# A change to a kernel

A Trainium2 kernel in raw Bass. Each change is traced through the code before it is run; then its result is given, and at the end why.

## The inputs

From the reference program:

~~~python
D_MODEL = 1024
BATCH = 1
SEQ = 512
DEPTH = 1
GRID_W = 64
CTX_LEN = 256
NORM_EPS = 1e-6
N_MOD = 6
NA_HEADS = 16
NA_HEAD_DIM = 64
NA_WIDTH = NA_HEADS * NA_HEAD_DIM
NA_KH = 8
NA_KW = 16
ROPE_BASE = 10000.0
SSD_WIDTH = 2 * D_MODEL
SSD_HEAD_DIM = 64
SSD_HEADS = SSD_WIDTH // SSD_HEAD_DIM
SSD_GROUPS = 4
SSD_STATE = 128
SSD_CONV = 5
SSD_CHUNK = 128
SSD_XBC = SSD_WIDTH + 2 * SSD_GROUPS * SSD_STATE
N_EXPERTS = 16
EXPERT_FF = 2048
EC_CAPACITY_FACTOR = 2
IN_COLS = 3 * NA_WIDTH + SSD_WIDTH + SSD_XBC + 2 * SSD_HEADS + 2 * D_MODEL
DEPTH_2 = 2
HEAD_DIM = 64
N_HEADS = D_MODEL // HEAD_DIM
N_HEADS_A = N_HEADS // 4
N_HEADS_B = N_HEADS // 4
N_HEADS_C = N_HEADS - N_HEADS_A - N_HEADS_B
WIDTH_A = N_HEADS_A * HEAD_DIM
WIDTH_B = N_HEADS_B * HEAD_DIM
WIDTH_C = N_HEADS_C * HEAD_DIM
DIFF_DIM = HEAD_DIM // 2
ROPE_THETA = 500000.0
ROPE_FRACTION = 4
Q_BLOCK = 128
MOBA_BLOCK = 256
MOBA_TOPK = 3
MOBA_Q_CHUNK = 32
SW_BLOCK = 128
CONV_WIDTH = 3
EPS = 1e-6
def setup_inputs(seed=0):
    out = dict(first_inputs(seed))
    for name, value in second_inputs(seed + 1).items():
        if name != "x":
            out[name + "_2"] = value
    return out
def setup_inputs(seed=0):
    import zlib
    import numpy as np
    out = dict(_drawn_inputs(seed))
    spreads = {}
    factors = {'norm_post_ffn': 7.358,
     'na_rpb': 8.0,
     'ssd_d_skip': 3.347,
     'g_mix_2': 3.477,
     'lambda_k1_2': 4.677,
     'lambda_q2_2': 3.232,
     'lambda_k2_2': 3.15,
     'g_diff_2': 5.768,
     'g_ffn_2': 3.087,
     'conv_b_2': 5.911,
     'g_final_2': 2.839}
    for name, (base, spread) in spreads.items():
        noise = np.random.default_rng([zlib.crc32(name.encode()), seed]).standard_normal(out[name].shape)
        drawn = base * np.exp(spread * noise) if base else spread * noise
        out[name] = jnp.asarray(drawn.astype(out[name].dtype))
    for name, factor in factors.items():
        out[name] = (out[name] * factor).astype(out[name].dtype)
    return out
~~~

## The kernel

This version passes the check below. Parts that the changes do not touch are left out, as marked.

~~~python
import itertools
import math
import numpy as np
import concourse.bass as bass
from concourse import mybir
from contextlib import ExitStack
F32 = mybir.dt.float32
I32 = mybir.dt.int32
ALU = mybir.AluOpType
ACT = mybir.ActivationFunctionType
AX = mybir.AxisListType
EPS = 1e-6
NEG = -1e30
MAGIC = 12582912.0
WSLOT = 2048
# ... lines 16 to 18 left out
    parts, at, n = [], {}, 0
# ... lines 20 to 22 left out
        at[name] = (n, n + a.shape[1])
# ... lines 24 to 26 left out
        at[group] = (sum(b - a for g, (a, b) in at.items() if len(g) == 1), n)
# ... lines 28 to 64 left out
        self.at, self.count, self.final = {}, {}, False
    def restart(self):
        self.count, self.final = {}, True
    def up(self, sem, *keys, by=1):
        v = self.count.get(id(sem), 0) + by
        self.count[id(sem)] = v
        for k in keys:
            assert self.at.setdefault(k, (sem, v)) == (sem, v), k
        return sem, by
    def now(self, sem, back=0):
        return sem, max(self.count.get(id(sem), 1) - back, 1)
# ... lines 76 to 94 left out
        free = [k for k in among or range(len(self.bufs)) if k not in self.held]
        k = min(free, key=lambda k: self.taken.get(k, k - 100))
        self.n += 1
        before, self.taken[k], self.user[k], self.place[key] = self.user.get(k), self.n, key, k
# ... lines 99 to 106 left out
    def of(self, key):
        return self.bufs[self.place.get(key, 0)]
# ... lines 109 to 136 left out
def idle(n):
    for _ in range(n):
        yield
def build(nc, A, out):
    ctx = ExitStack()
    with ctx:
# ... lines 143 to 145 left out
        def S(name):
            if name not in sems:
                sems[name] = ctx.enter_context(nc.semaphore(name))
            return sems[name]
        M = Marks()
        up, at, now, mark = M.up, M.get, M.now, M.mark
        def sb(a, n):
            return arena[:, a:a + n]
        def r3(ap, n):
            return ap.rearrange("p (a b) -> p a b", b=n)
        def bc(ap, n):
            return ap.unsqueeze(2).to_broadcast([ap.shape[0], ap.shape[1], n])
        def rep(ap, n):
            return ap.unsqueeze(1).to_broadcast([ap.shape[0], n, ap.shape[1]])
# ... lines 160 to 179 left out
        NW = 5
        WR = place(NW * WSLOT)
# ... lines 182 to 187 left out
        BASE = top[0]
# ... lines 189 to 193 left out
        PS = Pool([psum[:, 512 * i:512 * i + 512] for i in range(8)])
# ... lines 195 to 200 left out
        W = ring([WR[:, i * WSLOT:(i + 1) * WSLOT] for i in range(NW)])
        slots = list(range(NW))
        def sp_block(sp, key, nk, n, src):
            buf, before = W.take(key, slots)
# ... lines 205 to 207 left out
        def sp_cols(sp, nm, src, rows, c0, n, r0=0):
# ... lines 209 to 216 left out
        def open_bank(pe, key, pool):
            bank, before = PS.take(key, pool)
            if before:
                pe.wait_ge(*at("free", before))
            return bank
# ... lines 222 to 306 left out
        def act_tile_sums(act, nm, X, i, junk, halves=(0, 1)):
# ... lines 308 to 359 left out
        PB = BASE + 6144
# ... lines 361 to 369 left out
        one = lambda ap: ap.rearrange("a (n p) -> (a n) p", p=128)
# ... lines 371 to 405 left out
        def dve_ada_cols(dve, chunk, half, gain=None):
# ... lines 407 to 581 left out
        BF = r3(bufs(1, 3072)[0], 768)
# ... lines 583 to 642 left out
        def act_ada_rest(act):
            act_ssd_rows(act)
            yield from idle(5)
            before = None
            for chunk, half in ADA_REST[4:]:
# ... lines 648 to 654 left out
                before = ("gam", chunk, half)
# ... lines 656 to 829 left out
            dve.tensor_copy(ac3[:, :, 32:64], r3(b[:, 192:384], 32)).then_inc(*up(v, ("free", "ac"), ("ac",)))
# ... lines 831 to 878 left out
        def act_proj(act, g):
            def silu(i):
                prev = ("tx", g, i - 2, 4) if i > 1 else ("tx", g - 1, i + 2, 4)
                before = [("full", prev)] if g or i > 1 else []
                if g == 0 and i == 1:
                    before = [("full", ("BF", 3, 2))]
# ... lines 885 to 1416 left out
        def pool_rope(pool, key, tmp, cos):
            pool.wait_ge(*at("raw", key))
            pool.tensor_tensor(tmp[1], tmp[0], cos, ALU.mult).then_inc(*up(S("pool_rope"), ("cosd", key)))
        def dve_rope(dve, key, tmp, sin, half, dests, before=()):
            mask = [i + half if i < half else i - half if i < 2 * half else i for i in range(32)]
            v = S("dve_rope")
            dve.wait_ge(*at("raw", key))
            dve.stream_shuffle(tmp[2], tmp[0], mask).then_inc(*up(v))
            dve.wait_ge(*now(v))
            dve.tensor_tensor(tmp[2], tmp[2], sin, ALU.mult).then_inc(*up(v))
            dve.wait_ge(*now(v))
            dve.wait_ge(*at("cosd", key))
            for k in before:
                dve.wait_ge(*at(*k))
            for n, (d, part) in enumerate(dests):
                keys = [("roped", key)] if n == len(dests) - 1 else []
                dve.tensor_tensor(d, part(tmp[1]), part(tmp[2]), ALU.add).then_inc(*up(v, *keys))
# ... lines 1434 to 1464 left out
        DSLOT = o + 11264
# ... lines 1466 to 1469 left out
        nacos, nasin, near, edge = con("nacos"), con("nasin"), con("near"), con("edge")
# ... lines 1471 to 1477 left out
        class Near:
# ... lines 1479 to 1501 left out
            def values(self, u):
                V = nv2[u.n // 2]
                left = lambda j: lambda h: V[:, j, 64 * (4 * (u.n % 2) + 2 * u.r + h):64 * (4 * (u.n % 2) + 2 * u.r + h) + 64]
# ... lines 1505 to 1630 left out
        def dve_na_qk(dve, n, after=None):
# ... lines 1632 to 1662 left out
        GORDER = [("s", 0), ("s", 1), ("n", 0), ("n", 1)]
# ... lines 1664 to 1767 left out
        def pe_branch_quad(pe, p):
            (nm, nk), v = STAGES[p // 2], p % 2
            e = {"g": 0, "bs": 1, "bn": 3}[nm[0]]
            left, right = slice(0, 256), slice(256, 512)
# ... lines 1772 to 1798 left out
        def act_branches(act):
            for p in range(13):
                if p < 12:
                    (nm, nk), v = STAGES[p // 2], p % 2
                    act.wait_ge(*at("full", ("b1", p)))
                    if nm[0] == "g":
                        before = GORDER[GORDER.index(nm[1:]) - 1]
# ... lines 1806 to 1813 left out
                    act.activation(b_out(p)[:, 1, 0:256], PS.of(("b1", p))[:, 0:256], ACT.Copy, bias=0.0, scale=1.0).then_inc(
                        *up(S("act_pad"), ("free", ("b1", p)), ("bc", p)))
                if p and STAGES[(p - 1) // 2][0][0] == "g":
                    act.wait_ge(*at("b22", p - 1))
                    act.activation(b_out(p - 1), b_out(p - 1), ACT.Sigmoid, bias=0.0, scale=1.0).then_inc(*up(S("act_gate"), ("G2", p - 1)))
        def dve_branch_sums(dve, p):
            (nm, nk), v = STAGES[p // 2], S("dve_quad")
            parts = range(nk // 4)
            for k in range(nk // 2):
                dve.wait_ge(*at("wfull", (nm, k)))
# ... lines 1824 to 1827 left out
            for k in parts:
                dve.tensor_tensor(b_sum(p, 0, k), b_block(p, 0, 1, k), b_block(p, 0, 0, k), ALU.subtract).then_inc(*up(v))
            dve.wait_ge(*now(v))
            for k in parts:
                dve.tensor_tensor(b_sum(p, 1, k), b_block(p, 1, 1, k), b_sum(p, 0, k), ALU.subtract).then_inc(*up(v, *([("BT", p, 2)] if k == parts[-1] else [])))
            dve.wait_ge(*now(v))
            for k in parts:
                dve.tensor_tensor(b_sum(p, 2, k), b_block(p, 1, 0, k), b_sum(p, 1, k), ALU.subtract).then_inc(*up(v, *([("BT", p, 4)] if k == parts[-1] else [])))
            for k in parts:
                d = b_block(p, 0, 1, k)
                dve.tensor_tensor(d, b_block(p, 1, 1, k), d, ALU.subtract).then_inc(*up(v, *([("BT", p, 3)] if k == parts[-1] else [])))
        def dve_gate_sums(dve, t):
# ... lines 1840 to 1845 left out
            elif t == 1:
                dve.wait_ge(*at("BS", 0, 1))
                dve.tensor_tensor(s2, s1, a11, ALU.subtract).then_inc(*up(v, ("BS", 0, 2)))
            elif t == 2:
                dve.wait_ge(*at("full", (("g", "s", 0), 3)))
                dve.wait_ge(*at("BS", 0, 1))
                dve.tensor_tensor(a21, a11, a21, ALU.subtract).then_inc(*up(v, ("BS", 0, 3)))
            else:
                dve.wait_ge(*at("full", ("o2", "na", 7)))
                dve.wait_ge(*at("BS", 0, 2))
                dve.tensor_tensor(s4, a12, s2, ALU.subtract).then_inc(*up(v, ("BS", 0, 4)))
        Y_CUTS = ((0, 5), (5, 3))
        def dve_ssd_sums(dve, t):
# ... lines 1859 to 1862 left out
            if t == 0:
# ... lines 1864 to 1868 left out
                dve.tensor_tensor(s2, s1, a11, ALU.subtract).then_inc(*up(v, ("BS", 1, 2)))
            else:
                dve.wait_ge(*at("full", (("bs", 0), 3)))
                dve.wait_ge(*at("BS", 1, 2))
                dve.tensor_tensor(a21, a11, a21, ALU.subtract).then_inc(*up(v, ("BS", 1, 3)))
                for k in range(2):
                    dve.tensor_tensor(cut(s4, k), rows(1, 0, k), cut(s2, k), ALU.subtract).then_inc(*up(v, *([("BS", 1, 4)] if k else [])))
        def dve_near_sums(dve):
# ... lines 1877 to 1883 left out
            dve.tensor_tensor(s2, s1, a11, ALU.subtract).then_inc(*up(v, ("BS", 3, 2)))
            dve.tensor_tensor(a21, a11, a21, ALU.subtract).then_inc(*up(v, ("BS", 3, 3)))
            dve.wait_ge(*at("BS", 3, 2))
            dve.tensor_tensor(s4, a12, s2, ALU.subtract).then_inc(*up(v, ("BS", 3, 4)))
        def dve_branch_early(dve, p):
# ... lines 1889 to 1891 left out
            dve.tensor_tensor(b_out(p)[:, :, 0:256], r3(PS.of(key), 256), rep(b_out(p)[:, 1, 0:256], 2), ALU.add).then_inc(
                *up(S("dve_quad"), ("free", key), ("b11", p)))
        def dve_branch_late(dve, p):
            v, d = S("dve_quad"), b_out(p)
            near, far = d[:, 1, 0:256], d[:, 1, 256:512]
            four, seven = ("b45", p), ("b73", p)
            dve.wait_ge(*at("b11", p))
            dve.wait_ge(*at("full", seven))
            dve.tensor_tensor(far, PS.of(seven)[:, 0:256], near, ALU.add).then_inc(*up(v, ("b2", p)))
            dve.wait_ge(*at("full", four))
            dve.tensor_tensor(near, PS.of(four)[:, 256:512], near, ALU.add).then_inc(*up(v, ("b12", p)))
            dve.wait_ge(*at("b2", p))
            dve.tensor_tensor(d[:, :, 256:512], r3(PS.of(four), 256), rep(far, 2), ALU.add).then_inc(*up(v, ("free", four)))
            dve.wait_ge(*at("b12", p))
            dve.tensor_tensor(near, PS.of(seven)[:, 256:512], near, ALU.add).then_inc(*up(v, ("free", seven), ("b22", p)))
        def dve_branch_gated(dve, p):
# ... lines 1908 to 1910 left out
            dve.wait_ge(*at("b22", p))
# ... lines 1912 to 1933 left out
        X = r3(sb(BASE, 4096), 1024)
        HTm = r3(sb(SB + 11264, 4096), 512)
        HT2 = r3(sb(PB, 4096), 512)
# ... lines 1937 to 1944 left out
        def pe_out1_first(pe):
            banks = [open_bank(pe, (("wo1", h), 0), PALL) for h in range(2)]
            for a in (0, 6):
                for h in range(2):
                    for kt in range(a, min(a + 6, 8)):
                        if kt % 4 == 0:
                            pe.wait_ge(*at("wfull", (("wo1", h), kt // 4)))
# ... lines 1952 to 2038 left out
        ROPES = {"d": (tabs[2], tabs[3], 4), "b": (tabs[0], tabs[1], 8)}
# ... lines 2040 to 2083 left out
        def dve_lambdas(dve):
# ... lines 2085 to 2092 left out
            dve.tensor_tensor(lamv[:, 8:10], lamv[:, 6:8], lamv[:, 4:6], ALU.subtract).then_inc(*up(v))
# ... lines 2094 to 2150 left out
        def act_router(act):
            act.wait_ge(*at("logmax"))
            act.activation(aff, aff, ACT.Exp, bias=0.0, scale=1.0).then_inc(*up(S("act_router"), ("affe",)))
            for i in range(4):
                for hf_ in range(2):
                    act.wait_ge(*at("full", ("h2", i, hf_)))
                    act.activation(h2[:, i, hf_ * 512:hf_ * 512 + 512], PS.of(("h2", i, hf_)), ACT.Copy, bias=0.0, scale=1.0).then_inc(
                        *up(S("act_h2"), ("free", ("h2", i, hf_)), ("h2", i, hf_)))
        def dve_router(dve):
# ... lines 2160 to 2164 left out
            dve.tensor_tensor(r3(aff, 16), b, bc(sv16[:, 0:4], 16), ALU.subtract).then_inc(*up(v, ("free", "logits"), ("logmax",)))
# ... lines 2166 to 2172 left out
            for n in range(8):
                left = wrk[0:16, :] if n else PS.of("affT")[0:16, :]
                if n:
                    dve.wait_ge(*now(v))
                dve.max(m8[0:16, :], left).then_inc(*up(v))
                dve.wait_ge(*now(v))
                dve.match_replace(wrk[0:16, :], m8[0:16, :], left, -1.0).then_inc(*up(v, *([("taken",)] if n == 7 else [] if n else [("free", "affT")])))
# ... lines 2180 to 2225 left out
        def act_gather(act, m):
            key = ("xg", m, 1)
            act.wait_ge(*at("full", key))
            act.activation(xgb[:, 4:8, :], r3(PS.of(key), 128), ACT.Copy, bias=0.0, scale=1.0).then_inc(*up(S("act_xg"), ("free", key), ("xgs", m, 1)))
# ... lines 2230 to 2232 left out
            act.activation(PTm[m % 2], PS.of(("PT", m)), ACT.Copy, bias=0.0, scale=1.0).then_inc(*up(S("act_PT"), ("free", ("PT", m)), ("PTm", m)))
# ... lines 2234 to 2286 left out
        def act_X_back(act):
            for key in ((("e", 0, "u", 0), 0), (("e", 0, "u", 1), 0), (("d", 7, 0), 7)):
                act.wait_ge(*at("wfull" if key[0][0] == "d" else "wfree", key))
# ... lines 2290 to 2307 left out
        def sp_last_halves(sp):
            bufs = []
            for j in range(2):
                buf, before = W.take((("d", 7, j), 7), slots)
                sp.wait_ge(*at("wfree", before))
                bufs.append(r3(buf, 1024))
            for n in range(2):
                for j in range(2):
                    src = A["w_exp_down"][14 + j][1792:2048, HALF[n]].rearrange("(p k) n -> p k n", k=2)
                    if n:
                        sp.dma_start(bufs[j][:, :, HALF[1]], src).then_inc(*up(S(f"w_in{W.place[(('d', 7, j), 7)]}"), ("wfull", (("d", 7, j), 7)), by=16))
                    else:
                        sp.dma_start(bufs[j][:, :, HALF[0]], src).then_inc(*up(S("vec_in0" if j else "consts_in"), ("first_half", j), by=16))
        def pe_pair(pe, names, nkb, lhs, key):
            banks = [open_bank(pe, (key, n), PALL) for n in range(2)]
            for kb in range(nkb):
# ... lines 2324 to 2326 left out
                for j in range(2):
                    pe.wait_ge(*at("wfull", (names[j], kb)))
# ... lines 2329 to 2340 left out
        def pe_last_products(pe, banks, lhs):
            for n in range(2):
                for j in range(2):
                    pe.wait_ge(*(at("wfull", (("d", 7, j), 7)) if n else at("first_half", j)))
# ... lines 2345 to 2351 left out
        def pe_wide(pe, m, wn):
            banks = [open_bank(pe, (("hid", m, wn), c), PALL) for c in range(4)]
            for kt in range(8):
                for j in range(2):
                    pe.wait_ge(*at("wfull", (("e", m, wn, j), kt)))
# ... lines 2357 to 2396 left out
        def act_experts(act, m):
# ... lines 2398 to 2411 left out
            for n in range(1 if m == 7 else 2):
                key = (("yo", m), n)
                act.wait_ge(*at("full", key))
                act.activation(yob[:, n * 512:n * 512 + 512], PS.of(key), ACT.Copy, bias=0.0, scale=1.0).then_inc(
# ... lines 2416 to 2458 left out
        def act_moe_end(act):
            act.dma_start(gcon, gsrc).then_inc(*up(S("con_in"), ("gcon",), by=16))
            act.preload_act_table_set(LNEXP)
            for i in range(6):
# ... lines 2463 to 2466 left out
                if i > 1:
                    act_tile_cols(act, "r2", i - 2, 1, HT2, attn_scale(0), None)
# ... lines 2469 to 2471 left out
        def dve_moe_end(dve):
# ... lines 2473 to 2487 left out
            for i in range(4):
# ... lines 2489 to 2493 left out
                dve_tile_scaled(dve, "r2", i, 0, HT2, gmix2[:, 0:4])
# ... lines 2495 to 2498 left out
        o = PB + 4096
        sets2 = []
        for k in range(2):
            sets2.append((r3(sb(o, 1024), 512), r3(sb(o + 1024, 1024), 512), r3(sb(o + 2048, 1024), 256)))
# ... lines 2503 to 2505 left out
        tmp2 = [tuple(sb(o + 1536 * i + 512 * j, 512) for j in range(3)) for i in range(2)]; o += 3072
# ... lines 2507 to 2514 left out
        assert o <= DSLOT + 2 * WSLOT, o
        GROUPS = [(0, 256, 512, "d"), (768, 1024, 1280, "b"), (1536, 2048, 2560, "b"), (1792, 2304, 2816, "b")]
        o = PB + 4096
# ... lines 2518 to 2532 left out
        def sp_qk_2(sp, L, n):
            for nm, c0 in (("q2", GROUPS[n][0]), ("k2", GROUPS[n][1])):
                sp_cols(sp, (nm, L, n), A["w_in_2"][L], 1024, c0, 256)
                yield from idle(2)
        def sp_v_2(sp, L, n):
            sp_cols(sp, ("v2", L, n), A["w_in_2"][L], 1024, GROUPS[n][2], 256)
            yield from idle(4)
        def sp_proj_2(sp, L, n):
            yield from sp_qk_2(sp, L, n)
            yield from sp_v_2(sp, L, n)
        def rope2(L, n, r):
            return ("r2", L, n, r)
        def prev2(L, n, r):
            return rope2(L, n, r - 2) if r > 1 else rope2(L, n - 1, r + 2) if n else None
        def pe_qk_2(pe, L, n, pool):
            for r in range(4):
                nm, i = (("q2", "k2")[r // 2], L, n), r % 2
# ... lines 2550 to 2565 stand in the diff
                act.wait_ge(*at("full", key))
                if n > 1:
                    act.wait_ge(*at("full", ("o2", L, 2 * n - 3)))
                act.activation(sets2[n % 2][2][:, i, :], PS.of(key)[:, 0:256], ACT.Copy, bias=0.0, scale=1.0).then_inc(
                    *up(S("act_v"), ("free", key), ("V2", L, n, i)))
        def dve_v_2(dve, L, n, i):
            if i % 2 == 0:
                key = (("v2", L, n), i)
                dve.wait_ge(*at("full", key))
                if n > 1:
                    dve.wait_ge(*at("full", ("o2", L, 2 * n - 3)))
                dve.tensor_copy(sets2[n % 2][2][:, i, :], PS.of(key)[:, 0:256]).then_inc(*up(S("dve_v"), ("free", key), ("V2", L, n, i)))
        def act_qk_2(act, L, n):
            for r in range(4):
# ... lines 2580 to 2586 stand in the diff
        def dve_qk_2(dve, L, n):
            for r in range(4):
                if r:
# ... lines 2590 to 2606 stand in the diff
        def pe_first_2(pe, L, nm, v, tiles):
            for i in tiles:
                for h in range(2):
                    pe.wait_ge(*at("HT", nm, i, h))
                next(v)
            if tiles[-1] == 3:
                run(v)
                run(pe_qk_2(pe, L, 0, PALL))
        def pe_first_of_0(pe):
            v = pe_v_2(pe, 0, 0, PALL)
            for i in range(4):
                pe_tile_turn(pe, "r2", i, h2, (PALL, PALL))
                pe_first_2(pe, 0, "r2", v, (i,))
        def act_first_of_0(act):
            for i in range(4):
                act_v_2(act, 0, 0, i)
            run(act_qk_2(act, 0, 0))
        def dve_first_of_0(dve):
            for i in range(4):
                dve_v_2(dve, 0, 0, i)
            dve_pairs(dve)
            run(dve_qk_2(dve, 0, 0))
            dve_rope_2(dve, 0, 0, 3)
        class Causal:
# ... lines 2631 to 2634 left out
            def ready(self, u):
                return [("roped", rope2(self.id, u.n, t)) for t in (u.r, 2 + u.r)]
            def queries(self, u, a, z):
                return sets2[u.n % 2][0][a:z, u.r, 128 * u.qt:128 * u.qt + 128]
            def keys(self, u, a, z):
                return sets2[u.n % 2][1][a:z, u.r, 0:u.nk]
# ... lines 2641 to 2654 left out
            def values(self, u):
                V = sets2[u.n % 2][2]
                return [(lambda b, j=j: b[:, 128 * j:512], lambda h, j=j: V[:, j, 64 * (2 * u.r + h):64 * (2 * u.r + h) + 64],
                         lambda h, j=j: sb(PT2[u.pair % 2][h] + 512 * j, 512 - 128 * j)) for j in range(4)]
            def outs_before(self, p):
                return []
            def outs(self, p, b):
                return [(oT2[:, p, :], b)]
            def act_tables(self, act, i):
                pass
# ... lines 2665 to 2671 stand in the diff
                yield from idle(4)
        def pe_out_2(pe, L, pool):
            for j in (4, 5):
                pe.wait_ge(*at("oT2", L, j))
            for half in range(2):
                yield from pe_gemm(pe, ("wo", L, 0, half), 6, 512, range(4), lambda i, kt, w: oT2[:, kt, i * 128:(i + 1) * 128],
                                   lambda i, kt, w: w, pool, "pe_out2")
        def dve_out_2(dve, L):
            for half in range(2):
                for i in range(4):
# ... lines 2682 to 2685 left out
        def pe_last_out_2(pe, L):
            for j in (6, 7):
                pe.wait_ge(*at("oT2", L, j))
            for i in range(4):
                for half in range(2):
                    nm = ("wo", L, 6, half)
                    b = open_bank(pe, (nm, i), PALL)
                    if i == 0:
                        pe.wait_ge(*at("wfull", (nm, 0)))
                    for kt in range(2):
                        mm = pe.matmul(b, oT2[:, 6 + kt, i * 128:(i + 1) * 128], wt(nm, kt, 512), start=kt == 0, stop=kt == 1)
                    mm.then_inc(*up(S("pe_out2"), ("full", (nm, i)), *([("wfree", (nm, 0))] if i == 3 else [])))
# ... lines 2698 to 2700 left out
        def act_last_out_2(act, L):
            nm = ("f", L)
            for i in range(6):
                if i > 1:
                    act_tile_cols(act, nm, i - 2, 1, HT2, mlp_scale(L), None)
# ... lines 2706 to 2709 left out
        def dve_last_out_2(dve, L):
            nm = ("f", L)
            for i in range(6):
# ... lines 2713 to 2718 left out
                if i > 1:
                    dve_tile_cols(dve, nm, i - 2, 0, HT2, mlp_scale(L), None)
# ... lines 2721 to 2723 left out
        def sp_mlp(sp, L):
            Wu = A["w_up_2"][L]
            for s in range(11):
                for kg in range(2):
                    key = (("up", L, s), kg)
                    buf, before = W.take(key, slots)
                    if before:
                        sp.wait_ge(*at("wfree", before))
                    for v in range(2):
                        sp.dma_start(r3(buf, 512)[:, :, 256 * v:256 * v + 256],
                                     Wu[kg * 512:kg * 512 + 512, 2816 * v + 256 * s:2816 * v + 256 * s + 256].rearrange("(k p) n -> p k n", p=128)).then_inc(
                            *up(S(f"w_in{W.place[key]}"), ("wfull", key) if v else ("whalf", key), by=16))
# ... lines 2736 to 2746 left out
        def d_block(L, d, q, h, half):
            return r3(W.of((("dn", L, d), q)), 1024)[:, h, HALF[half]]
        def d_act(d, kt, far):
            i = d + 2 * far
# ... lines 2751 to 2755 left out
        def pe_down_product(pe, L, d, k, q):
# ... lines 2757 to 2763 left out
            if k == 1:
                pe.wait_ge(*at("wfull", (("dn", L, d), q)))
# ... lines 2766 to 2776 left out
        def pe_down(pe, L, d, between=lambda q: None):
# ... lines 2778 to 2800 left out
        def pe_up_quad(pe, L, p):
            s, v = QUADS[p]
            left, right = slice(0, 256), slice(256, 512)
            b = open_bank(pe, ("u1", L, p), PALL)
            pe.wait_ge(*at("wfull", (("up", L, s), 0)))
            pe_up_product(pe, L, p, 1, b[:, left], ("full", ("u1", L, p)))
            b = open_bank(pe, ("u26", L, p), PALL)
            pe.wait_ge(*at("wfull", (("up", L, s), 1)))
# ... lines 2809 to 2822 left out
        def pe_up_first(pe, L):
            nm = ("up", L, 0)
            banks = [open_bank(pe, (nm, i), PALL) for i in range(4)]
            for t in range(2):
                for i in range(4):
                    if t == 0 and 0 < i < 3:
                        pe_tile_turn(pe, ("f", L), i + 1, xnb, (PALL, PALL))
                    for kt in range(8):
                        if i == 0 and kt % 4 == 0:
                            if t == 0:
                                pe.wait_ge(*at("wfull", (nm, kt // 4)))
# ... lines 2834 to 2846 left out
        def act_mlp(act, L):
            for n in range(4):
# ... lines 2849 to 2852 left out
                act.activation(pads3[n][:, 2:514], PS.of(key), ACT.Copy, bias=0.0, scale=1.0).then_inc(*up(S("act_pad"), ("free", key), ("pad3", L, n)))
                if n > 1:
                    act_gate(act, L, n - 2)
            for p, (s, v) in enumerate(QUADS):
# ... lines 2857 to 2859 left out
                act.activation(pads3[b % 4][:, 2:258], PS.of(("u1", L, p))[:, 0:256], ACT.Copy, bias=0.0, scale=1.0).then_inc(
# ... lines 2861 to 2864 left out
        def act_down_copy(act, L, d):
# ... lines 2866 to 2869 left out
            act.activation(ht, PS.of(key), ACT.Copy, bias=0.0, scale=1.0).then_inc(*up(S("act_pad"), ("free", key), ("d1", L, d)))
# ... lines 2871 to 2887 left out
        def pool_tap(pool, L, n):
# ... lines 2889 to 2892 left out
            pool.tensor_scalar(accs3[n % 4], pads3[n % 4][:, 0:512], w3(L, 0, ti_of(s, i)), None, ALU.mult).then_inc(*up(S("pool_acc"), ("acc3", L, n)))
        def dve_mlp(dve, L):
# ... lines 2895 to 2901 left out
            near, far = [HT2[:, 4 * k:4 * k + 4, 0:256] for k in range(2)], [HT2[:, 4 * k:4 * k + 4, 256:512] for k in range(2)]
            dve.tensor_tensor(QS[0], far[0], far[1], ALU.add).then_inc(*up(v))
            dve.wait_ge(*now(v))
            dve.tensor_tensor(QS[1], QS[0], near[0], ALU.subtract).then_inc(*up(v))
            dve.wait_ge(*now(v))
            dve.tensor_tensor(QS[2], near[1], QS[1], ALU.subtract).then_inc(*up(v, ("QS", L, 2)))
            for k in (5, 7, 6, 4):
                dve_quad_sum(dve, L, 0, k)
            for n in range(4):
                if n == 3:
                    dve.wait_ge(*at("full", (("up", L, 0), 3)))
                    dve.tensor_tensor(far[0], near[0], far[0], ALU.subtract).then_inc(*up(v, ("QS", L, 3)))
# ... lines 2914 to 2930 left out
        def dve_quad_early(dve, L, p):
# ... lines 2932 to 2934 left out
            dve.tensor_tensor(q_pads(p, 2, 258), r3(PS.of(key), 256), rep(pads3[q_unit(p, 1) % 4][:, 2:258], 2), ALU.add).then_inc(
                *up(S("dve_quad"), ("free", key), ("c11", L, p)))
        def dve_quad_late(dve, L, p):
            v, pad = S("dve_quad"), pads3[q_unit(p, 1) % 4]
            near, far = pad[:, 2:258], pad[:, 258:514]
            four, seven = ("u45", L, p), ("u73", L, p)
            dve.wait_ge(*at("c11", L, p))
            dve.wait_ge(*at("full", seven))
            dve.tensor_tensor(far, PS.of(seven)[:, 0:256], near, ALU.add).then_inc(*up(v, ("c2", L, p)))
            dve.wait_ge(*at("full", four))
            dve.tensor_tensor(near, PS.of(four)[:, 256:512], near, ALU.add).then_inc(*up(v, ("c1", L, p)))
            dve.wait_ge(*at("c2", L, p))
            dve.tensor_tensor(q_pads(p, 258, 514), r3(PS.of(four), 256), rep(far, 2), ALU.add).then_inc(*up(v, ("free", four)))
            dve.wait_ge(*at("c1", L, p))
            dve.tensor_tensor(near, PS.of(seven)[:, 256:512], near, ALU.add).then_inc(*up(v, ("free", seven), ("c22", L, p)))
        def dve_quad_sum(dve, L, p, k):
            s, v = QUADS[p]
            nm, q, d = ("up", L, s), QT[p % 2], S("dve_quad")
            left = [r3(W.of((nm, h)), 512)[:, :, 256 * v:256 * v + 128] for h in range(2)]
            right = [r3(W.of((nm, h)), 512)[:, :, 256 * v + 128:256 * v + 256] for h in range(2)]
            q1, q2, q3, q4 = (q[:, 4 * t:4 * t + 4, :] for t in range(4))
            if k == 5:
                for h in range(2):
                    dve.wait_ge(*at("wfull", (nm, h)))
                if p > 1:
                    dve.wait_ge(*at("full", ("u73", L, p - 2)))
                dve.tensor_tensor(q1, right[0], left[0], ALU.subtract).then_inc(*up(d, ("Q", L, p, 5)))
            elif k == 7:
                dve.tensor_tensor(q3, right[1], right[0], ALU.subtract).then_inc(*up(d, ("Q", L, p, 7)))
            elif k == 6:
                dve.wait_ge(*at("Q", L, p, 5))
                dve.tensor_tensor(q2, right[1], q1, ALU.subtract).then_inc(*up(d, ("Q", L, p, 6)))
            else:
                dve.wait_ge(*at("Q", L, p, 6))
                dve.tensor_tensor(q4, left[1], q2, ALU.subtract).then_inc(*up(d, ("Q", L, p, 4)))
# ... lines 2970 to 2982 left out
        def dve_down_sums(dve, L, d, q):
            v, g = S("dve_quad"), 11 * d + q
            b11, b12, b21, b22 = (d_block(L, d, q, h, half) for h in range(2) for half in range(2))
# ... lines 2986 to 2988 left out
            dve.wait_ge(*at("wfull", (("dn", L, d), q)))
# ... lines 2990 to 2996 left out
            dve.tensor_tensor(t1, b12, b11, ALU.subtract).then_inc(*up(v))
            dve.tensor_tensor(s1, a21, a22, ALU.add).then_inc(*up(v, ("DS1", L, d, q)))
            dve.tensor_tensor(b12, b22, b12, ALU.subtract).then_inc(*up(v))
            dve.wait_ge(*at("DS1", L, d, q))
            dve.tensor_tensor(t2, b22, t1, ALU.subtract).then_inc(*up(v, ("DT2", L, d, q)))
            dve.tensor_tensor(s2, s1, a11, ALU.subtract).then_inc(*up(v, ("DS2", L, d, q)))
            dve.tensor_tensor(a21, a11, a21, ALU.subtract).then_inc(*up(v))
            dve.wait_ge(*at("DT2", L, d, q))
            dve.tensor_tensor(t4, b21, t2, ALU.subtract).then_inc(*up(v))
            dve.wait_ge(*at("DS2", L, d, q))
            dve.tensor_tensor(s4, a12, s2, ALU.subtract).then_inc(*up(v, ("DS", L, d, q)))
        def dve_down_out(dve, L, d, nm):
            v, near, far = S("dve_X"), X[:, d, :], X[:, d + 2, :]
            p1, p2, p3, p4, p5, p6, p7 = (("dp", L, d, k) for k in range(1, 8))
            dve.wait_ge(*at("d1", L, d))
            dve.tensor_tensor(near[:, 0:512], ht, near[:, 0:512], ALU.add).then_inc(*up(v))
            dve.wait_ge(*at("full", p2))
            dve.wait_ge(*now(v))
            dve.tensor_tensor(near[:, 0:512], PS.of(p2), near[:, 0:512], ALU.add).then_inc(*up(v, ("free", p2), ("X", nm, d, 0)))
            dve.wait_ge(*at("full", p6))
            dve.tensor_tensor(ht, PS.of(p6), ht, ALU.add).then_inc(*up(v, ("free", p6), ("d16", L, d)))
            dve.wait_ge(*at("full", p5))
            dve.tensor_tensor(near[:, 512:1024], PS.of(p5), near[:, 512:1024], ALU.add).then_inc(*up(v, ("dn1", L, d)))
            dve.tensor_tensor(far[:, 512:1024], PS.of(p5), far[:, 512:1024], ALU.add).then_inc(*up(v, ("free", p5), ("df1", L, d)))
            dve.wait_ge(*at("dn1", L, d))
            dve.tensor_tensor(near[:, 512:1024], ht, near[:, 512:1024], ALU.add).then_inc(*up(v, ("dn2", L, d)))
            dve.tensor_tensor(far[:, 0:512], ht, far[:, 0:512], ALU.add).then_inc(*up(v, ("df0", L, d)))
            dve.wait_ge(*at("full", p3))
            dve.wait_ge(*at("dn2", L, d))
            dve.tensor_tensor(near[:, 512:1024], PS.of(p3), near[:, 512:1024], ALU.add).then_inc(*up(v, ("free", p3), ("X", nm, d, 1)))
            dve.wait_ge(*at("df1", L, d))
            dve.tensor_tensor(far[:, 512:1024], ht, far[:, 512:1024], ALU.add).then_inc(*up(v, ("dout", L, d)))
            dve.wait_ge(*at("full", p4))
            dve.wait_ge(*at("df0", L, d))
            dve.tensor_tensor(far[:, 0:512], PS.of(p4), far[:, 0:512], ALU.add).then_inc(*up(v, ("free", p4), ("df2", L, d)))
            dve.wait_ge(*at("full", p7))
            dve.wait_ge(*at("df2", L, d))
            dve.tensor_tensor(far[:, 0:512], PS.of(p7), far[:, 0:512], ALU.add).then_inc(*up(v, ("X", nm, d + 2, 0)))
            dve.wait_ge(*at("dout", L, d))
            dve.tensor_tensor(far[:, 512:1024], PS.of(p7), far[:, 512:1024], ALU.add).then_inc(*up(v, ("free", p7), ("X", nm, d + 2, 1)))
# ... lines 3037 to 3056 left out
        def act_between(act):
# ... lines 3058 to 3063 left out
            for i in (0, 2):
                act_tile_cols(act, nm, i, 1, HT2, attn_scale(1), None)
# ... lines 3066 to 3069 left out
            act_tile_cols(act, nm, 1, 1, HT2, attn_scale(1), None)
            act_tile_cols(act, nm, 3, 1, HT2, attn_scale(1), None)
            act_v_2(act, 1, 0, 1)
            act_v_2(act, 1, 0, 3)
            run(act_qk_2(act, 1, 0))
        def dve_between(dve):
# ... lines 3076 to 3081 left out
            dve_tile_cols(dve, nm, 0, 0, HT2, attn_scale(1), None)
            dve_down_sums(dve, 0, 1, 7)
            dve_tile_cols(dve, nm, 2, 0, HT2, attn_scale(1), None)
# ... lines 3085 to 3089 left out
            dve_v_2(dve, 1, 0, 0)
            dve_tile_cols(dve, nm, 1, 0, HT2, attn_scale(1), None)
            dve_v_2(dve, 1, 0, 2)
            dve_tile_cols(dve, nm, 3, 0, HT2, attn_scale(1), None)
            run(dve_qk_2(dve, 1, 0))
            dve_rope_2(dve, 1, 0, 3)
# ... lines 3096 to 3127 left out
        def sp_program(sp):
            slots[:] = range(NW)
            sp_start(sp)
            weave(sp_bc(sp), sp_ada_rest(sp), 1)
            weave(sp_proj(sp, 0), sp_dt(sp), 0.5, 1.0)
            for g in range(3):
                run(sp_proj(sp, g + 1))
            for part in (sp_na_qk(sp, 0), sp_na_qk(sp, 1), sp_na_v(sp, 0), sp_na_v(sp, 1), sp_na_qk(sp, 2), sp_na_qk(sp, 3)):
                run(part)
            sp_branch_ssd(sp)
            sp_branch_na(sp)
            sp_out1(sp)
# ... lines 3140 to 3152 stand in the diff
            pe_start(pe)
            weave(pe_bc(pe), pe_ada_rest(pe), 1)
            banks = PALL[:]
            proj = pe_proj(pe, 0, banks)
            weave(take(proj, 5), pe_dt(pe), 0.5, 1.0)
            banks[:] = PG1
            filler = chain(proj, *[pe_proj(pe, g, PG1) for g in (1, 2, 3)], pe_na_qk(pe, 0, PG1), pe_na_qk(pe, 1, PG1))
            pace(chain(*[pe_chunks(pe, g, PA1) for g in range(4)]), filler, PLAN0, False)
            V0 = pe_na_v(pe, 0, PG)
            pace(pe_att_2(pe, NEAR, PA), chain(filler, take(V0, 2), pe_finish_last(pe, PG), V0, pe_na_v(pe, 1, PG), pe_na_qk(pe, 2, PG), pe_na_qk(pe, 3, PG), pe_branch_ssd(pe, PG)), PLAN1)
# ... lines 3163 to 3171 left out
            for L in range(2):
# ... lines 3173 to 3176 left out
                pace(pe_att_2(pe, CAUSAL[L], PA), chain(*[pe_proj_2(pe, L, n, PG) for n in (1, 2, 3)], pe_out_2(pe, L, PG)), PLAN2)
# ... lines 3178 to 3181 left out
        def act_program(act):
# ... lines 3183 to 3203 left out
            for L in range(2):
# ... lines 3205 to 3208 left out
                pace(act_att_2(act, CAUSAL[L]), chain(*[act_proj_2(act, L, n) for n in (1, 2, 3)]), PLAN2)
# ... lines 3210 to 3212 left out
        def dve_program(dve):
# ... lines 3214 to 3225 left out
            pace(dve_att_2(dve, NEAR), chain(filler, take(V0, 2), idle(2), V0, dve_na_v(dve, 1), dve_na_qk(dve, 2), dve_na_qk(dve, 3, 2), dve_branch_ssd(dve)), PLAN1)
# ... lines 3227 to 3286 left out
    consts, at = shape_constants()
# ... lines 3288 to 3298 left out
~~~

## The check

Each version is built for the chip and then run in the instruction-level simulator with its race detector on. The run must end, and the outputs must be finite and agree with the reference within bounds. A version can fail by a data race, a semaphore race, a deadlock, NaN or inf, wrong values, a read of memory that it has not written, or a refusal by the build. The simulator fills memory that was never written with NaN and refuses most reads of bytes that still belong to an earlier tile. The race detector takes semaphore waits and drains, with what follows from them, as order. Queue order serves between TensorE's matmuls and transposes, except in the row-tile case below; on another engine it does not order a compute instruction's write after an earlier compute instruction's read, whatever the distance. It also counts as data races, when nothing orders them, two engines on one PSUM bank and 32-partition quadrant, reads included; two matmuls from different row tiles of one tiling mode into one bank and quadrant; and two Pool instructions in which different Q7 cores both read or both write the same 16 partitions, the cores being counted from each operand's start partition. A wait on an engine's compute instruction covers its earlier compute instructions. Most reads of SBUF or PSUM bytes last written under another tensor's name are refused, padding included.

## Change 1, to the kernel above

~~~diff
--- before.py
+++ after.py
@@ -2550,16 +2550,98 @@
                 mm = pe_rope_proj(pe, nm, i, HT2, rope2(L, n, r), pool)
                 mm.then_inc(*up(S("pe_qk"), ("full", (rope2(L, n, r), "raw")), *([("wfree", (nm, 0))] if i else [])))
                 yield
+        QKS = [r3(sb(DSLOT + 2 * WSLOT + 1024 * t, 1024), 256) for t in range(4)]
+        QKT = [r3(WR[:, 4 * WSLOT + 512 * t:4 * WSLOT + 512 * t + 512], 128) for t in range(3)]
+        RAW = [r3(sb(PB + 4096 + 6144 + 3072 + 6656, 3072), 1536)[:, :, 0:512], r3(WR[:, 3 * WSLOT:3 * WSLOT + 1024], 512)]
+        def qk_block(L, n, x, h, right):
+            return r3(W.of(((("q2", "k2")[x], L, n), 0)), 256)[:, 4 * h:4 * h + 4, 128 * right:128 * right + 128]
+        def pe_qk_product(pe, L, n, x, k, b, *keys):
+            w = {1: qk_block(L, n, x, 0, 0), 2: qk_block(L, n, x, 1, 0), 3: qk_block(L, n, x, 1, 1), 4: QKT[2], 5: QKT[0], 6: QKT[1], 7: qk_block(L, n, x, 0, 1)}[k]
+            r = {1: HT2[:, 0:4, 0:256], 2: HT2[:, 4:8, 0:256], 3: QKS[2], 4: HT2[:, 4:8, 256:512], 5: QKS[0], 6: QKS[1], 7: QKS[3]}[k]
+            for kt in range(4):
+                mm = pe.matmul(b, w[:, kt, :], r[:, kt, :], start=kt == 0, stop=kt == 3)
+            if keys:
+                mm.then_inc(*up(S("pe_qk"), *keys))
+        def pe_qk_pairs(pe, L, n, pool):
+            left, right = slice(0, 256), slice(256, 512)
+            for x in range(2):
+                nm, u = (("q2", "k2")[x], L, n), (L, n, x)
+                b = open_bank(pe, ("k1", u), pool)
+                pe.wait_ge(*at("wfull", (nm, 0)))
+                pe_qk_product(pe, L, n, x, 1, b[:, left], ("full", ("k1", u)))
+                b = open_bank(pe, ("k26", u), pool)
+                pe_qk_product(pe, L, n, x, 2, b[:, left])
+                pe.wait_ge(*at("KT", u, 6))
+                pe.wait_ge(*at("KS", L, 2))
+                pe_qk_product(pe, L, n, x, 6, b[:, right], ("full", ("k26", u)))
+                yield
+                b = open_bank(pe, ("k45", u), pool)
+                pe.wait_ge(*at("KT", u, 4))
+                pe_qk_product(pe, L, n, x, 4, b[:, left])
+                pe_qk_product(pe, L, n, x, 5, b[:, right], ("full", ("k45", u)))
+                b = open_bank(pe, ("k73", u), pool)
+                pe.wait_ge(*at("KT", u, 7))
+                pe.wait_ge(*at("KS", L, 4))
+                pe_qk_product(pe, L, n, x, 7, b[:, left])
+                pe_qk_product(pe, L, n, x, 3, b[:, right], ("full", ("k73", u)), ("wfree", (nm, 0)))
+                yield
+        def pool_qk_sums(pool, L, n, x):
+            nm, u, v = (("q2", "k2")[x], L, n), (L, n, x), S("pool_acc")
+            (b11, b12), (b21, b22) = [[qk_block(L, n, x, h, right) for right in range(2)] for h in range(2)]
+            pool.wait_ge(*at("wfull", (nm, 0)))
+            if (n, x) != (1, 0):
+                pool.wait_ge(*at("full", ("k45", (L, n, 0) if x else (L, n - 1, 1))))
+            pool.tensor_tensor(QKT[0], b12, b11, ALU.subtract).then_inc(*up(v))
+            pool.wait_ge(*now(v))
+            pool.tensor_tensor(QKT[1], b22, QKT[0], ALU.subtract).then_inc(*up(v, ("KT", u, 6)))
+            pool.wait_ge(*now(v))
+            pool.tensor_tensor(QKT[2], b21, QKT[1], ALU.subtract).then_inc(*up(v, ("KT", u, 4)))
+            pool.tensor_tensor(b12, b22, b12, ALU.subtract).then_inc(*up(v, ("KT", u, 7)))
+        def dve_token_sums_2(dve, L):
+            v = S("dve_quad")
+            near, far = [HT2[:, 4 * k:4 * k + 4, 0:256] for k in range(2)], [HT2[:, 4 * k:4 * k + 4, 256:512] for k in range(2)]
+            dve.tensor_tensor(QKS[0], far[0], far[1], ALU.add).then_inc(*up(v, ("KS", L, 1)))
+            dve.wait_ge(*at("KS", L, 1))
+            dve.tensor_tensor(QKS[1], QKS[0], near[0], ALU.subtract).then_inc(*up(v, ("KS", L, 2)))
+            dve.tensor_tensor(QKS[3], near[0], far[0], ALU.subtract).then_inc(*up(v))
+            dve.wait_ge(*at("KS", L, 2))
+            dve.tensor_tensor(QKS[2], near[1], QKS[1], ALU.subtract).then_inc(*up(v, ("KS", L, 4)))
+        def dve_qk_early(dve, L, n, x):
+            u, v, d = (L, n, x), S("dve_quad"), RAW[x]
+            dve.wait_ge(*at("full", ("k26", u)))
+            dve.wait_ge(*at("kc1", u))
+            dve.tensor_tensor(d[:, :, 0:256], r3(PS.of(("k26", u)), 256), rep(d[:, 1, 0:256], 2), ALU.add).then_inc(*up(v, ("free", ("k26", u)), ("k6", u)))
+        def act_qk_copy(act, L, n, x):
+            u = (L, n, x)
+            act.wait_ge(*at("full", ("k1", u)))
+            for r in (2 * x, 2 * x + 1) if n > 1 else (2, 3):
+                act.wait_ge(*at("roped", rope2(L, max(n - 1, 0), r)))
+            act.activation(RAW[x][:, 1, 0:256], PS.of(("k1", u))[:, 0:256], ACT.Copy, bias=0.0, scale=1.0).then_inc(*up(S("act_raw"), ("free", ("k1", u)), ("kc1", u)))
+        def dve_qk_late(dve, L, n, x):
+            u, v, d = (L, n, x), S("dve_quad"), RAW[x]
+            near, far = d[:, 1, 0:256], d[:, 1, 256:512]
+            four, seven = ("k45", u), ("k73", u)
+            dve.wait_ge(*at("k6", u))
+            dve.wait_ge(*at("full", seven))
+            dve.tensor_tensor(far, PS.of(seven)[:, 0:256], near, ALU.add).then_inc(*up(v, ("k2", u)))
+            dve.wait_ge(*at("full", four))
+            dve.tensor_tensor(near, PS.of(four)[:, 256:512], near, ALU.add).then_inc(*up(v, ("k12", u)))
+            dve.wait_ge(*at("k2", u))
+            dve.tensor_tensor(d[:, :, 256:512], r3(PS.of(four), 256), rep(far, 2), ALU.add).then_inc(*up(v, ("free", four)))
+            dve.wait_ge(*at("k12", u))
+            dve.tensor_tensor(near, PS.of(seven)[:, 256:512], near, ALU.add).then_inc(*up(v, ("free", seven), ("raw", rope2(L, n, 2 * x)), ("raw", rope2(L, n, 2 * x + 1))))
         V_ORDER = (0, 2, 1, 3)
         def pe_v_2(pe, L, n, pool, order=range(4)):
             yield from pe_gemm(pe, ("v2", L, n), 8, 256, order, lambda i, kt, w: HT2[:, kt, i * 128:(i + 1) * 128], lambda i, kt, w: w, pool, "pe_v")
         def pe_proj_2(pe, L, n, pool):
-            yield from pe_qk_2(pe, L, n, pool)
+            yield from pe_qk_pairs(pe, L, n, pool)
             yield from pe_v_2(pe, L, n, pool)
+        def rope_tmp(n, r):
+            return (RAW[r // 2][:, r % 2, :], *tmp2[r % 2][1:]) if n else tmp2[r % 2]
         def dve_rope_2(dve, L, n, r):
             _, sin, half = ROPES[GROUPS[n][3]]
             before = [("full", ("s2", L, last_unit(CAUSAL[L].units, n - 2), 1))] if n > 1 else []
-            dve_rope(dve, rope2(L, n, r), tmp2[r % 2], sin, half, [(sets2[n % 2][r // 2][:, r % 2, :], lambda t: t)], before)
+            dve_rope(dve, rope2(L, n, r), rope_tmp(n, r), sin, half, [(sets2[n % 2][r // 2][:, r % 2, :], lambda t: t)], before)
         def act_v_2(act, L, n, i):
             if i % 2:
                 key = (("v2", L, n), i)
@@ -2580,7 +2662,10 @@
                 act_rope(act, rope2(L, n, r), tmp2[r % 2], prev2(L, n, r), 1.0)
                 yield
         def act_proj_2(act, L, n):
-            yield from act_qk_2(act, L, n)
+            for x in range(2):
+                yield
+                act_qk_copy(act, L, n, x)
+                yield
             for i in range(4):
                 act_v_2(act, L, n, i)
                 yield
@@ -2590,17 +2675,49 @@
                     dve_rope_2(dve, L, n, r - 1)
                 yield
         def dve_proj_2(dve, L, n):
-            yield from dve_qk_2(dve, L, n)
-            for i in range(4):
-                if i == 0:
-                    dve_rope_2(dve, L, n, 3)
-                dve_v_2(dve, L, n, i)
-                yield
+            if n == 1:
+                dve_token_sums_2(dve, L)
+            yield
+            dve_qk_early(dve, L, n, 0)
+            yield
+            dve_qk_late(dve, L, n, 0)
+            yield
+            dve_qk_early(dve, L, n, 1)
+            dve_rope_2(dve, L, n, 0)
+            yield
+            dve_rope_2(dve, L, n, 1)
+            dve_qk_late(dve, L, n, 1)
+            dve_v_2(dve, L, n, 0)
+            yield
+            dve_rope_2(dve, L, n, 2)
+            yield
+            dve_rope_2(dve, L, n, 3)
+            dve_v_2(dve, L, n, 2)
+            yield
+            yield
         def pool_proj_2(pool, L, n):
-            for r in range(4):
-                pool_rope(pool, rope2(L, n, r), tmp2[r % 2], ROPES[GROUPS[n][3]][0])
-                yield
-            yield from idle(4)
+            if n == 0:
+                for r in range(4):
+                    pool_rope(pool, rope2(L, n, r), tmp2[r % 2], ROPES[GROUPS[n][3]][0])
+                return
+            if n == 1:
+                pool_qk_sums(pool, L, 1, 0)
+            yield
+            yield
+            pool_qk_sums(pool, L, n, 1)
+            yield
+            pool_cos_2(pool, L, n, 0)
+            yield
+            if n < 3:
+                pool_qk_sums(pool, L, n + 1, 0)
+            yield
+            pool_cos_2(pool, L, n, 1)
+            yield
+            yield from idle(2)
+        def pool_cos_2(pool, L, n, x):
+            for r in (2 * x, 2 * x + 1):
+                pool.wait_ge(*at("roped", prev2(L, n, r)))
+                pool_rope(pool, rope2(L, n, r), rope_tmp(n, r), ROPES[GROUPS[n][3]][0])
         def sp_first_2(sp, L):
             run(sp_v_2(sp, L, 0))
             run(sp_qk_2(sp, L, 0))
@@ -2665,7 +2782,7 @@
             def pool_tables(self, pool, i):
                 pass
         CAUSAL = [Causal(L) for L in range(2)]
-        PLAN2 = [1, 0] * 4 + [1, 1, 0, 0, 1, 1, 0, 1] + [1] * 11 + [0] + [0, 1] * 4 + [1] * 9
+        PLAN2 = [1, 0] * 4 + [1, 1, 0, 0, 1, 1, 0, 1] + [1] * 11 + [1, 1, 0, 1, 0, 1, 0, 0, 0] + [1] * 9
         def sp_out_2(sp, L, kt0, nk):
             for half in range(2):
                 sp_cols(sp, ("wo", L, kt0, half), A["w_out_2"][L], 128 * nk, 512 * half, 512, r0=kt0)
@@ -3140,13 +3257,17 @@
             wait_all(sp, [("full", ("b73", 3)), ("full", ("b73", 11)), ("uT", 7), ("oT2", "na", 6), ("oT2", "na", 7)])
             for m in range(8):
                 sp_experts(sp, m)
-            slots[:] = [*range(NW), NW + 2, NW + 3]
             for L in range(2):
+                slots[:] = range(3)
                 sp_first_2(sp, L)
                 for n in range(3):
                     run(sp_proj_2(sp, L, n + 1))
+                sp.wait_ge(*at("full", ("k73", (L, 3, 1))))
+                sp.wait_ge(*at("roped", rope2(L, 3, 3)))
+                slots[:] = range(NW)
                 run(sp_out_2(sp, L, 0, 6))
                 run(sp_out_2(sp, L, 6, 2))
+                slots[:] = [*range(NW), NW + 2, NW + 3]
                 sp_mlp(sp, L)
             sp_end(sp)
         def pe_program(pe):
~~~

### Trace

1. Diff in order.
 - New `QKS` (4×1024 columns at `DSLOT + 2*WSLOT`), `QKT` (3×512 in W slot 4), `RAW[0]` (strided, on `tmp2[·][0]`) and `RAW[1]` (1024 columns in W slot 3).
 - `pe_qk_product` and `pe_qk_pairs`: seven products into banks k1, k26, k45, k73.
 - `pool_qk_sums`, `dve_token_sums_2`, `dve_qk_early`, `act_qk_copy`, `dve_qk_late`, `rope_tmp`.
 - The `proj_2` generators on PE, ACT, DVE and Pool are rewritten for n = 1..3.
 - `PLAN2`: nine entries are reordered.
 - `sp_program`: slots become `range(3)`, then `range(NW)` after two waits, then seven slots for the MLP.

2. Algebra. Let A11=b11ᵀ, A12=b21ᵀ, A21=b12ᵀ, A22=b22ᵀ, B11=near0, B21=near1, B12=far0, B22=far1.
 - QKT0=A21−A11, QKT1=A22−A21+A11, QKT2=A12−QKT1, b12 becomes A22−A21.
 - QKS0=B12+B22, QKS1=QKS0−B11, QKS2=B21−QKS1, QKS3=B11−B12.
 - U=P1+P6. Expanding, U+P4+P7 = A11B12+A12B22, U+P5+P7 = A21B12+A22B22, and U+P5+P3 = A21B11+A22B21.
 - `dve_qk_early` leaves P1+P2 in d[0] near and U in d[1] near. `dve_qk_late` makes far=U+P7, near=U+P5, d[0] far=P4+U+P7, d[1] far=P5+U+P7, near+=P3.
 
 All four blocks are right, with P2/P6, P4/P5 and P7/P3 in the left/right halves that the code reads.

3. Shapes. `qk_block` is [128,4,128]; w[:,kt,:] is 128×128, r[:,kt,:] is 128×256, output 256 columns of a bank. Two closed groups share a bank in disjoint columns, the first finished before the second starts. Each DVE op has one PSUM input; Pool touches only SBUF. All of this is legal.

4. Are all PE operands awaited? P6 waits `KT 6` and `KS 2`; P5 uses QKT0 and QKS0, written earlier on the same engines, so those waits cover them. P4 waits `KT 4`. P7 waits `KT 7` and `KS 4`; QKS3 precedes QKS2 on DVE. P3 uses unmodified b22 and QKS2. Closed.

5. Pool reuse. For (1,1), `full k45 (L,1,0)` is awaited before QKT0 is rewritten; P6 precedes it on PE, so QKT1 is free too. The in-place b12 write follows QKT0's read through `now(v)`. PE still reads b11 and b21 meanwhile, which Pool only reads. The slot is refilled after `wfree` on P3, which follows `KT 7`.

6. Pair (1,0) has no k45 wait. Is slot 4 free of expert or MLP data? Pool waits `wfull q2 (L,1)`. With three slots, the order is v2_0, q2_0, k2_0, q2_1, so that DMA takes v2_0's slot and waits its `wfree`, set by PE after all four token tiles. For L=1 the last tile needs all down products; for L=0 the expert products stand before it on PE. The earlier slot-4 reads are thus ordered before Pool.

7. Does `QKS` collide? Its length is 4096, two slots. The old assert `o <= DSLOT + 2*WSLOT` bounds the attention tiles below it, which fits this range being slots NW+2 and NW+3; the ring extension is left out. Those slots are withdrawn until the MLP. `dve_token_sums_2` follows `dve_rope_2(dve, L, 0, 3)`, whose `raw` follows PE products over complete HT2, so both HT2 and the old weight reads are settled.

8. Handing back: SP waits `full k73 (L,3,1)`, the last read of QKT and QKS, and `roped (L,3,3)`, after both shuffle and Pool's cosine. RAW[1] is finished too. Slots 3, 4 and the two extra ones are safe to refill.

9. RAW reuse. At n=1 ACT waits `roped` (0,2),(0,3); at n=3 x=0 it waits (2,0),(2,1). That covers the old `tmp2[·][0]` readers and RAW's readers on both engines. The DVE write of d[0] follows `kc1`. `tmp[1]` is rewritten by Pool after `prev2`, e.g. (1,0) after (0,2). `tmp[2]` of r is rewritten after r−1's `now(v)` waits, which cover r−2's add. RAW[0]'s offset needs hidden lines 2503-2505 to take 15872 columns; those are not shown.

10. In `dve_qk_late`, near is read by the first add and written by the second with only `full four` between. A same-engine write after a read: is it a race? `dve_branch_late` and `dve_quad_late` have exactly this pair and satisfy the same detector, so the detector has already judged this sequence. It remains the least comfortable line.

11. Step counts per n: PE 4+4, ACT 4+4, DVE 8 yields, Pool 1+1+1+1+1+1+2 = 8. At step 2 PE writes k45/k73 and ACT/DVE free k1/k26; DVE step 2 needs only PE step 1. Step 3 on DVE needs PE step 2. Pool step 3 needs k45 of PE step 2; Pool step 4 needs raw of DVE step 3; DVE step 4 needs Pool step 4. Pool step 5 needs PE step 4 and q2 of n+1, whose slot was freed at PE step 2. No cycle in the filler.

12. `roped(n,2)` moves from DVE step 4 to step 6. In `PLAN2` both old and new have 18 trailing entries with 13 ones; steps 21-24 move from entries 29, 31, 33, 35 to 27, 28, 30, 32. So `roped(3,2)`, at step 22, falls on entry 28 rather than 31. `pace` and unit order are left out, so slack against PE's attention is unproved, but the reorder compensates in the right direction.

13. Slot deadlock between layers. Assuming 22 up and 22 down takes cycling over seven slots, the order starts 8, 7, one of {3,4}, then the three low slots. Take 38 (q=5 of d=1) lands in the first low slot, q=6 and 7 in the others. v2 therefore needs only q=5 freed. The q and k loads follow all down products. No hang appears.

14. No printed line yields a fault. The riskiest access is Pool's first write of `QKT[0]` into slot 4, closed by `pool.wait_ge(*at("wfull", (nm, 0)))` through v2's `wfree`. Residual risks are the hidden pacing and the RAW[0] offset. The forecast is a pass.

Verdict before the run: it passes the check (chance of passing: 69 in 100).

### Result

The version passed the check. It also gave the right result on a Trainium2 chip.

## Why change 1 passed

A near version was refused by the build:

~~~text
AssertionError: tensor_tensor: in0 and in1 cannot both be in PSUM; an instruction reads at most one non-scalar input from PSUM (copy one to SBUF first)
  line 122, in pace: next(filler, None)
  line 129, in chain: yield from part
  line 2674, in dve_proj_2: dve_qk_early(dve, L, n, 0)
  line 2612, in dve_qk_early: dve.tensor_tensor(d[:, 1, 0:256], PS.of(("k26", u))[:, 256:512], EARLY(u), ALU.add).then_inc(*up(v, ("k6", u)))
~~~

From that version to this one:

~~~diff
--- before.py
+++ after.py
@@ -2569,5 +2569,5 @@
                 b = open_bank(pe, ("k1", u), pool)
                 pe.wait_ge(*at("wfull", (nm, 0)))
-                pe_qk_product(pe, L, n, x, 1, b[:, left])
+                pe_qk_product(pe, L, n, x, 1, b[:, left], ("full", ("k1", u)))
                 b = open_bank(pe, ("k26", u), pool)
                 pe_qk_product(pe, L, n, x, 2, b[:, left])
@@ -2610,8 +2610,12 @@
             u, v, d = (L, n, x), S("dve_quad"), RAW[x]
             dve.wait_ge(*at("full", ("k26", u)))
-            dve.tensor_tensor(d[:, 1, 0:256], PS.of(("k26", u))[:, 256:512], EARLY(u), ALU.add).then_inc(*up(v, ("k6", u)))
-            dve.tensor_tensor(d[:, 0, 0:256], PS.of(("k26", u))[:, 0:256], EARLY(u), ALU.add).then_inc(*up(v, ("free", ("k1", u)), ("free", ("k26", u))))
-        def EARLY(u):
-            return PS.of(("k1", u))[:, 0:256]
+            dve.wait_ge(*at("kc1", u))
+            dve.tensor_tensor(d[:, :, 0:256], r3(PS.of(("k26", u)), 256), rep(d[:, 1, 0:256], 2), ALU.add).then_inc(*up(v, ("free", ("k26", u)), ("k6", u)))
+        def act_qk_copy(act, L, n, x):
+            u = (L, n, x)
+            act.wait_ge(*at("full", ("k1", u)))
+            for r in (2 * x, 2 * x + 1) if n > 1 else (2, 3):
+                act.wait_ge(*at("roped", rope2(L, max(n - 1, 0), r)))
+            act.activation(RAW[x][:, 1, 0:256], PS.of(("k1", u))[:, 0:256], ACT.Copy, bias=0.0, scale=1.0).then_inc(*up(S("act_raw"), ("free", ("k1", u)), ("kc1", u)))
         def dve_qk_late(dve, L, n, x):
             u, v, d = (L, n, x), S("dve_quad"), RAW[x]
@@ -2659,5 +2663,8 @@
                 yield
         def act_proj_2(act, L, n):
-            yield from idle(4)
+            for x in range(2):
+                yield
+                act_qk_copy(act, L, n, x)
+                yield
             for i in range(4):
                 act_v_2(act, L, n, i)
~~~

The decisive rule is in both the message and the Trainium skill's PSUM page: a VectorE instruction takes at most one tensor input from PSUM.

The place nearest to breaking is `dve_qk_early`, which must add P1 (bank k1) to P2 and P6 (bank k26). The near version passed `PS.of(("k26", u))[:, 256:512]` and `EARLY(u)`, that is `PS.of(("k1", u))[:, 0:256]`, to one `tensor_tensor`. The message names that line.

In this version `act_qk_copy` first moves k1 into `RAW[x][:, 1, 0:256]`, and the DVE add reads one PSUM operand plus `rep(d[:, 1, 0:256], 2)` from SBUF. The order is kept by `("full", ("k1", u))` on product 1, then `dve.wait_ge(*at("kc1", u))`. The copy's `roped` waits keep it from overwriting `RAW` while earlier ropes still use it.

In `dve_qk_late` every add likewise pairs one bank with `near` or `far` in SBUF, and `dve_token_sums_2` reads no PSUM at all.

On a chip, the page says, the second PSUM input would read as zeros with no error; the near version was not run.

The trace in hindsight. The forecast was right. Step 3 decided it, in one clause. Its "each DVE op has one PSUM input" is false as written: the four ops of `dve_token_sums_2` have none, so the true count is at most one.

Step 11 is false: "DVE step 2 needs only PE step 1". It also waits `kc1`, which ACT issues in its own step 2. No cycle follows. Step 8 calls k73 the last read of QKT, but products 7 and 3 read `b12` and `b22`; the last read of QKT is product 5 in k45, which PE runs earlier, so the wait covers it. Step 13's "The q and k loads follow all down products" does not follow from its own count, by which those loads wait only for q=6 and q=7; it is PE's use of them that comes after the down products.

Steps 6, 7, 9, 12 and 13 rest partly on left-out lines (the ring extension, `RAW[0]`'s offset, `pace`, slot cycling). Step 10 closes on passing code alone: between the read of `near` and its overwrite only `full four` is awaited. The run settles the offset, pacing and detector doubts for the simulator; the chip gave the right result too.

To carry over. When a change combines partial products from two PSUM banks on VectorE, check that each add takes only one of them from PSUM, and that the SBUF copy of the other is awaited.
